# A change to a kernel

A Trainium2 kernel in raw Bass. Each change is traced through the code before it is run; then its result is given, and at the end why.

## The inputs

From the reference program:

~~~python
D_MODEL = 1024
BATCH = 1
SEQ = 512
DEPTH = 2
CHUNK = 64
Q_BLOCK = 128
N_A_LAYERS = DEPTH // 2
N_B_LAYERS = DEPTH - N_A_LAYERS
CONV_WIDTH = 31
D_FF = 4 * D_MODEL
N_HEADS = 8
QK_NOPE_DIM = 128
QK_ROPE_DIM = 64
QK_HEAD_DIM = QK_NOPE_DIM + QK_ROPE_DIM
V_HEAD_DIM = 128
Q_LORA_RANK = 384
KV_LORA_RANK = 256
ROPE_BASE = 10000.0
RMS_EPS = 1e-6
LN_EPS = 1e-5
DEPTH_2 = 1
DN_HEADS = 4
DN_HEAD_DIM = 128
DN_WIDTH = DN_HEADS * DN_HEAD_DIM
DN_QKV_WIDTH = 3 * DN_WIDTH
DN_CONV = 4
DN_CHUNK = 64
SWA_HEADS = 8
SWA_KV_HEADS = 2
SWA_HEAD_DIM = 64
SWA_GROUP = SWA_HEADS // SWA_KV_HEADS
SWA_WIDTH = SWA_HEADS * SWA_HEAD_DIM
SWA_KV_WIDTH = SWA_KV_HEADS * SWA_HEAD_DIM
WINDOW = 128
SWA_BLOCK = 128
REL_BUCKETS = 32
REL_MAX_DIST = 128
N_BRANCHES = 2
D_FF_2 = ((8 * D_MODEL // 3 + 255) // 256) * 256
D_IN = DN_QKV_WIDTH + DN_WIDTH + 2 * DN_HEADS + SWA_WIDTH + 2 * SWA_KV_WIDTH + N_BRANCHES * D_MODEL
EPS = 1e-6
_drawn_inputs = setup_inputs
def setup_inputs(seed=0):
    out = dict(first_inputs(seed))
    for name, value in second_inputs(seed + 1).items():
        if name != "x":
            out[name + "_2"] = value
    return out
def setup_inputs(seed=0):
    import zlib
    import numpy as np
    out = dict(_drawn_inputs(seed))
    spreads = {}
    factors = {'conv_b_pw1': 2.763,
     'conv_ln_b': 2.687,
     'mla_q_norm_g': 3.72,
     'attn_norm_2': 8.0,
     'dn_out_norm_2': 8.0,
     'swa_q_norm_2': 8.0,
     'swa_k_norm_2': 8.0,
     'swa_sinks_2': 200.0,
     'rel_bias_2': 23.291,
     'ffn_norm_2': 7.877}
    for name, (base, spread) in spreads.items():
        noise = np.random.default_rng([zlib.crc32(name.encode()), seed]).standard_normal(out[name].shape)
        drawn = base * np.exp(spread * noise) if base else spread * noise
        out[name] = __import__('jax').numpy.asarray(drawn.astype(out[name].dtype))
    for name, factor in factors.items():
        out[name] = (out[name] * factor).astype(out[name].dtype)
    return out
~~~

## The kernel

This version passes the check below. Parts that the changes do not touch are left out, as marked.

~~~python
import math
from contextlib import ExitStack
import concourse.bass as bass
from concourse import mybir
from concourse.alu_op_type import AluOpType as ALU
F32 = mybir.dt.float32
F32R = mybir.dt.float32r
ACT = mybir.ActivationFunctionType
AX_X = mybir.AxisListType.X
P = 128
SEQ = 512
TT = SEQ // P
# ... lines 13 to 24 left out
DN_H, DN_TAPS, DN_CH = 4, 4, 64
# ... lines 26 to 44 left out
for _name, _n in (("max", 8), ("neg_max", 8), ("row_sum", 8), ("sink_exp", 8),
                  ("ba", 8 * TT), ("beta", DN_H * TT), ("dt_in", DN_H * TT), ("decay", DN_H * TT),
                  ("soft", DN_H * TT), ("cum", DN_H * TT),                   ("beta_exp", DN_H * TT), ("rev_exp", DN_H * TT), ("a_log", DN_H), ("dt_bias", DN_H),
# ... lines 48 to 57 left out
    VEC[_name] = _at
    _at += _n
N_VEC = _at
START, WIDTH = {}, []
for _name, _w in (("pw1", [CW] * 8), ("pw2", [CW] * 4), ("ffn_0", [CW] * 32), ("latent", [CW] * 3),
                  ("uk", [512] * 4), ("uq", [768] * 6), ("uv", [512] * 4), ("wo", [CW] * 4),
                  ("ffn_1", [CW] * 32), ("sk", [CW]), ("sq", [CW] * 2), ("sv_ba", [DT * (P + 8)]),
                  ("qkv", [CW] * 6), ("z", [CW] * 2), ("side", [1536] * 8), ("gate0", [CW] * 4),
                  ("dn", [1024] * 4),
                  ("w_out", [CW] * 4), ("ffn_2", [CW] * 30 + [1536] * 4)):
    START[_name] = len(WIDTH)
    WIDTH += _w
N_CHUNK = len(WIDTH)
STAGES = ([("mix0_pre", 8, 8), ("ln", 8, 8), ("kv", 2, 2), ("q", 3, 3), ("attn2", 0, 8)]
# ... lines 72 to 78 stand in the diff
for _i, (_name, _n, _r) in enumerate(STAGES):
    STAGE_NO[_name], SQUARES0[_name], READS0[_name], SQUARES[_name] = _i, _a, _b, _n
    _a += _n
    _b += _r
    _banks = (6, 7) if _name in ("swa_k0", "swa_k1", "swa_q2", "swa_q3") else (4, 5)
    STAT_BANKS[_name] = _banks
    ROOTS_BEFORE[_name], READS_BEFORE[_name] = _last.get(_banks, (0, 0))
    _last[_banks] = (_i + 1, _b)
SPLIT0 = {}
_a = 0
for _name, _n in (("mix0_pre", 8), ("ln", 8), ("kv", 2), ("q", 3), ("heads", 8), ("attn2", 8), ("swa", 4), ("dn", 4)):
    SPLIT0[_name] = _a
    _a += _n
def runs(first, last, breaks=()):
# ... lines 93 to 100 left out
def build(nc, A, out):
    ctx = ExitStack()
    with ctx:
        def sb(name, shape, dt=F32):
            return ctx.enter_context(nc.sbuf_tensor(name, shape, dt))
        def sem(name):
# ... lines 107 to 115 left out
        Y = sb("Y", [P, DT, SEQ])
        Z = sb("Z", [P, 16, SEQ])
        E = sb("E", [P, 6, SEQ])
        SQ = sb("SQ", [P, 2, SEQ])
        NT = sb("NT", [P, 2, SEQ])
# ... lines 121 to 124 left out
        ps = ctx.enter_context(nc.psum_tensor("ps", [P, 8, SEQ], F32))
# ... lines 126 to 135 left out
        ident, ones, half_ones = map(const, ("ident", "ones", "half_ones"))
# ... lines 137 to 146 left out
        V = Z[:, 8:16, :].rearrange("p (t a) n -> p t (a n)", t=TT)
# ... lines 148 to 167 left out
        def by_head(t):
            return t.rearrange("p (h n) -> p h n", n=P)
        spread, row_exp, a_mat, a_turn = E[:, 0, :], E[:, 1, :], E[:, 2, :], Y[:, 5, :]
        level_mask = E[:, 0, :]
        qk, kbe = (E[:, 3, :], E[:, 4, :]), E[:, 5, :]
        state, turn_mask, junk = Y[:, 4, :], SQ[:, 0, :], SQ[:, 1, :]
        v_new = (Y[:, 2, :], Y[:, 3, :])
        state_w = (by_head(NT[:, 0, :]), by_head(Y[:, 0, :]))
        state_q = (by_head(NT[:, 1, :]), by_head(Y[:, 1, :]))
        swap = K[:, DN_CH:DN_CH + P]
        def own_rows(n):
            return slice(n % 2 * DN_CH, (n % 2 + 1) * DN_CH)
        def other_rows(n):
            return own_rows(n + 1)
        def tile_cols(t):
            return slice(t * P, (t + 1) * P)
# ... lines 184 to 187 left out
        def vb_u(t):
            return Z[:, 2 * DN_H:3 * DN_H, tile_cols(t)]
        inverse = (Y[:, 6, :], Y[:, 7, :])
        HALF = SEQ // 2
        TOK = (slice(0, HALF), slice(HALF, SEQ))
        sq_half = SQ[:, :, :].rearrange("p a (h n) -> p (a h) n", n=HALF)
        presum, PRE_SUMS = NT[:, 0, :], (6, 4, 6, 6, 6)
        LATENT_BANK = 6
        POST = (ps[:, 4, 0:HALF], ps[:, 5, 0:HALF])
        ROWS, KK, KQ, K_TOK, V_TOK, A_TURN, W_BANK, U_BANK = 5, 2, 3, 0, 1, 5, 0, 1
# ... lines 198 to 204 left out
        raw_loaded = [sem("raw_loaded_even"), sem("raw_loaded_odd")]
        hi_ready, lo_ready, chunk_done = sem("hi_ready"), sem("lo_ready"), sem("chunk_done")
        pair_free = [sem("pair_free_even"), sem("pair_free_odd")]
        ones_loaded, vecs_loaded, onehot_loaded = sem("ones_loaded"), sem("vecs_loaded"), sem("onehot_loaded")
        consts_loaded, x_loaded = sem("consts_loaded"), [sem(f"x_loaded_{i}") for i in range(DT // 2)]
        eps_ready, pads_zeroed, y_zeroed = sem("eps_ready"), sem("pads_zeroed"), sem("y_zeroed")
        dve_step, act_step = sem("dve_step"), sem("act_step")
        post_sq, post_added, evac_half, half_done, post_summed, post_root, scaled, resid_half = map(
            sem, ("post_sq", "post_added", "evac_half", "half_done", "post_summed", "post_root", "scaled",
                  "resid_half"))
        pre_hi, pre_lo, q_hi, q_lo, pre_sq, pre_added, pre_summed, pre_root = map(
            sem, ("pre_hi", "pre_lo", "q_hi", "q_lo", "pre_sq", "pre_added", "pre_summed", "pre_root"))
        squares_ready, squares_summed = sem("squares_ready"), sem("squares_summed")
        root_ready, root_read = sem("root_ready"), sem("root_read")
        split_hi, split_done = sem("split_hi"), sem("split_done")
        first_hi, first_lo, squares_added = sem("first_hi"), sem("first_lo"), sem("squares_added")
        out_hi, out_lo = sem("out_hi"), sem("out_lo")
        gate_ready, taps_done, conv_ready = sem("gate_ready"), sem("taps_done"), sem("conv_ready")
        diag_ready, pe_taps_done, products_scaled, products_added = map(
            sem, ("diag_ready", "pe_taps_done", "products_scaled", "products_added"))
        shift_summed, shift_ready, tile_shifted, products_shifted, rest_summed, rest_squared, var_ready, centred = map(
            sem, ("shift_summed", "shift_ready", "tile_shifted", "products_shifted", "rest_summed", "rest_squared", "var_ready",
                  "centred"))
        mean_ready, rest_centred = sem("mean_ready"), sem("rest_centred")
        hidden_sq, hidden_hi, hidden_ready = map(sem, ("hidden_sq", "hidden_hi", "hidden_ready"))
        out_stored = sem("out_stored")
        tables_loaded, rows_loaded = sem("tables_loaded"), sem("rows_loaded")
        rel_summed, rel_copied, rel_stored, bias_loaded, rel_ones = map(
            sem, ("rel_summed", "rel_copied", "rel_stored", "bias_loaded", "rel_ones"))
        rotated, roped = sem("rotated"), sem("roped")
        scores_ready, max_ready, probs_ready, probs_scaled, probs_turned, probs_back, pv_done = map(
            sem, ("scores_ready", "max_ready", "probs_ready", "probs_scaled", "probs_turned", "probs_back",
                  "pv_done"))
        slot_done, slot_free, z_free, dn_sq, dn_summed, dn_root, dn_normed = map(
            sem, ("slot_done", "slot_free", "z_free", "dn_sq", "dn_summed", "dn_root", "dn_normed"))
        ba_ready, softplus_in, softplus_out, decay_ready, decay_summed, decay_exps, beta_exp_ready = map(
            sem, ("ba_ready", "softplus_in", "softplus_out", "decay_ready", "decay_summed", "decay_exps",
                  "beta_exp_ready"))
        dn_taps_done, dn_silu_ready = sem("dn_taps_done"), sem("dn_silu_ready")
        spread_ready, rows_summed, products_ready, tokens_turned = map(
# ... lines 245 to 252 stand in the diff
        z_ready = sem("z_ready")
        gated_ready, merged_ready, side_gate, side_clamped, side_gated, branch_stored, branch_loaded = map(
            sem, ("gated_ready", "merged_ready", "side_gate", "side_clamped", "side_gated", "branch_stored",
                  "branch_loaded"))
        block = ctx.enter_context(nc.Block())
        def tap(k, j, h=0):
            if isinstance(h, int):
                return vec("w_dw", k * DT + 2 * h + j)
            return PV[:, bass.ds(h * 2 + (VEC["w_dw"] + k * DT + j), 1)]
        def shifted(k, j, h=0):
            t = 2 * h + j if isinstance(h, int) else h * 2 + j
            return U[:, t, k:k + SEQ] if isinstance(h, int) else U[:, bass.ds(t, 1), k:k + SEQ]
        def gated(eng, j, h=0):
# ... lines 266 to 284 left out
        def rs_pair(tok=slice(0, SEQ)):
# ... lines 286 to 288 left out
        def gate_and_value(c):
            banks = ps[:, pair(c):pair(c) + 2, :]
            if c < START["ffn_2"] + 2:
                return banks[:, :, 0:HALF], banks[:, :, HALF:SEQ]
            return banks[:, 0:1, :], banks[:, 1:2, :]
        def in_form(c, t):
            return t.rearrange("p (a n) -> p a n", n=HALF if c < START["ffn_2"] + 2 else SEQ)
        def gated_blocks():
            c0, k0 = START["ffn_2"], 0
# ... lines 298 to 301 left out
        def _(sp):
            def load(c, h=0):
                p, w = c % 2, WIDTH[c]
                if c >= 2:
                    sp.wait_ge(lo_ready, h * 2 + (c - 1))
# ... lines 307 to 310 left out
                sp.dma_start(dst, src).then_inc(raw_loaded[p], 16)
            n = CONST_COLS["ones"][1]
            for j in range(0, DT, 2):
                sp.dma_start(resid[:, j:j + 2, :], A["x"][:, j:j + 2, :]).then_inc(x_loaded[j // 2], 16)
            sp.wait_ge(x_loaded[1], 16)
            sp.dma_start(K[:, 0:n], A["consts"][:, 0:n]).then_inc(ones_loaded, 16)
            sp.dma_start(PV[:, :], A["vecs"]).then_inc(vecs_loaded, 16)
            load(0)
            load(1)
            sp.dma_start(K[:, n:N_CONST], A["consts"][:, n:N_CONST]).then_inc(consts_loaded, 16)
            sp.dma_start(small[0:BUCKETS, COLS["rel"][0]:COLS["rel"][1]], A["rel_bias"]).then_inc(rows_loaded, 16)
            for n in ("a_log", "dt_bias", "sinks"):
                sp.dma_start(cols(n), A[n].partition_broadcast(P)).then_inc(rows_loaded, 16)
            sp.dma_start(Z[:, 13:16, :], A["tables"]).then_inc(tables_loaded, 16)
            for c, n in runs(2, N_CHUNK, (START["pw2"] + 2, START["ffn_1"] + 4)
                              + tuple(range(START["ffn_0"] + 4, START["ffn_0"] + 5 + SW_H)) + tuple(range(START["side"] + 4, START["side"] + 13))):
                if START["side"] + 4 <= c < START["side"] + 12:
                    j = c - START["side"] - 4
                    emptied(sp, START["side"] + j)
# ... lines 330 to 336 stand in the diff
                            "t p n -> p t n")).then_inc(branch_loaded, 16)
                if c == START["pw2"] + 2:
                    sp.wait_ge(conv_ready, DT)
                    sp.dma_start(onehot, A["onehot"]).then_inc(onehot_loaded, 16)
                if START["ffn_0"] + 4 <= c < START["ffn_0"] + 4 + SW_H:
                    sp.wait_ge(rel_copied, 1)
                    i = c - START["ffn_0"] - 4
                    sp.dma_start(rel_scratch.ap()[i:i + 1], rel_rows[i:i + 1, :].unsqueeze(1).to_broadcast(
                        [1, P, RELW])).then_inc(rel_stored, 16)
                if c == START["ffn_1"] + 4:
                    sp.wait_ge(rel_stored, 16 * SW_H)
                    sp.wait_ge(resid_half, DT * (MIX1 + 1))
                    for h in range(SW_H):
                        src = bass.AP(rel_scratch, h * P * RELW + P - 1, [[RELW - 1, P], [1, 2 * P]])
                        sp.dma_start(bias[:, h, :], src).then_inc(bias_loaded, 16)
                if n > 3:
                    with sp.Fori(0, n // 2) as h:
# ... lines 354 to 360 left out
            for m in range(4):
                emptied(sp, N_CHUNK - 4 + m)
                sp.dma_start(out[:, 2 * m:2 * m + 2, :], resid[:, 2 * m:2 * m + 2, :]).then_inc(out_stored, 16)
            sp.wait_ge(out_stored, 64)
        @block.gpsimd
        def _(pool):
# ... lines 367 to 401 left out
                shift(j)
            rest(DT + 1)
            pool.wait_ge(mean_ready, 1)
            for j in range(DT // 2, DT):
                pool.tensor_tensor(Y[:, j, :], Y[:, j, :], RS[:, :], ALU.subtract).then_inc(rest_centred, 1)
            def out_rest():
                c = START["w_out"]
                p = c % 2
                pool.wait_ge(out_hi, 1)
                pool.wait_ge(chunk_done, c - 1)
                pool.tensor_tensor(wlo[:, p, 0:CW // 2], wraw[:, p, 0:CW // 2], whi[:, p, 0:CW // 2],
                                   ALU.subtract).then_inc(out_lo, 1)
                pool.wait_ge(hi_ready, c + 1)
# ... lines 415 to 421 stand in the diff
                    out_rest()
                    continue
                if n > 3:
                    with pool.Fori(0, n // 2) as h:
                        rest(c, h)
                        rest(c + 1, h)
                    if n % 2:
                        rest(c + n - 1)
                else:
                    for k in range(n):
                        rest(c + k)
        @block.scalar
        def _(act):
# ... lines 435 to 439 left out
            def head(c, h=0):
# ... lines 441 to 447 left out
                act.activation(whi[:, p, 0:w], wraw[:, p, 0:w], ACT.Copy).then_inc(hi_ready, 1)
# ... lines 449 to 465 left out
            def split_heads(name, dst, n=8, j0=0):
                for j in range(j0, j0 + n):
                    act.wait_ge(root_read, READS0[name] + j + 1)
                    act.activation(dst(j), NT[:, (SPLIT0[name] + j) % 2, :], ACT.Copy).then_inc(split_hi, 1)
            def root_table():
                act.preload_act_table_set("natural_log_exp_and_others")
            def boundary(i):
                last = LAST[i]
# ... lines 474 to 485 left out
                def high(s, j, half):
                    (name, at, hi, _), hi_sem, _, _ = pre_norms(i)[s]
                    act.wait_ge(resid_half, DT * i + DT // 2 * half + j // 2 + 1)
                    act.activation(hi[:, j, TOK[half]], resid[:, j, TOK[half]], ACT.Copy,
# ... lines 490 to 495 left out
                for m in range(2):
# ... lines 497 to 503 left out
                    if m == 0 and i == MIX0:
                        act.wait_ge(rel_summed, 1)
                        act.activation(rel_rows, ps[0:SW_H, 6, 0:RELW], ACT.Copy).then_inc(rel_copied, 1)
# ... lines 507 to 543 left out
            def first_weights(c, half):
                w = slice(half * CW // 2, (half + 1) * CW // 2)
                if half == 0:
                    act.wait_ge(raw_loaded[c], 16)
                return act.activation(whi[:, c, w], wraw[:, c, w], ACT.Copy)
# ... lines 549 to 560 left out
            def tap_weights(j, h=0):
                if not isinstance(h, int) or j + 2 * h >= 2:
                    act.wait_ge(pe_taps_done, h * 2 + (j - 1))
                for k in range(PE_TAPS):
                    ins = act.activation(diag[j % 2][k], ident, ACT.Copy, scale=tap(k, j, h))
# ... lines 566 to 572 left out
            def conv_products(j, h=0):
                gated(act, j, h)
                for i in range(POOL_TAPS):
# ... lines 576 to 581 left out
                    act.activation(product[i].unsqueeze(1), src.unsqueeze(1) if isinstance(h, int) else src, ACT.Copy,
# ... lines 583 to 585 left out
            for i in range(LAST_TAPS):
                act.activation(last_diag[i], ident, ACT.Copy, scale=tap(PE_TAPS + POOL_TAPS + i, 1, DT // 2 - 1))
# ... lines 588 to 599 left out
            for j in range(2):
                tap_weights(j, DT // 2 - 1)
                if j:
                    act.wait_ge(shift_summed, 1)
                    step(act.activation(ps[:, SHIFT, :], ps[:, SHIFT, :], ACT.Copy, scale=1.0 / P))
                    act.activation(RS[:, :], ps[:, SHIFT, :], ACT.Copy).then_inc(shift_ready, 1)
# ... lines 606 to 617 left out
            act.activation(RS[:, :], ps[:, REST_MEAN, :], ACT.Copy, scale=1.0 / D).then_inc(mean_ready, 1)
# ... lines 619 to 622 left out
            for j in range(DT):
# ... lines 624 to 628 left out
                act.activation(hh[:, j, :], NT[:, (base + j) % 2, :], ACT.Copy).then_inc(split_hi, 1)
# ... lines 630 to 658 left out
            def copy_pair(c, dst):
                multiplied(act, c)
                act.activation(dst, ps[:, pair(c):pair(c) + 2, :], ACT.Copy).then_inc(pair_free[c % 2], 1)
            pre_root_of(FFN0)
            c0 = START["latent"]
# ... lines 664 to 688 left out
            for m in range(6):
                copy_pair(START["uq"] + m, (SQ[:, :, :], rope_raw)[m] if m < 2 else Y[:, 2 * m - 4:2 * m - 2, :])
                head(START["uq"] + m + 2)
            act.wait_ge(roped, 5)
            for m in range(4):
                c = START["uv"] + m
                multiplied(act, c)
                act.activation(V[:, :, m * 256:(m + 1) * 256],
                               ps[:, pair(c):pair(c) + 2, :].rearrange("p b (t n) -> p (b t) n", n=256),
                               ACT.Copy).then_inc(pair_free[c % 2], 1)
# ... lines 699 to 702 left out
            def attend(n_keys, scale, group, dst):
                def back(it):
# ... lines 705 to 708 left out
                    act.activation(SQ[:, it % 2, 0:nk], ps[:, TURN[it % 2], 0:nk], ACT.Copy).then_inc(probs_back, 1)
                def output(g):
                    act.wait_ge(pv_done, group * (g + 1))
                    act.activation(dst(g), ps[:, OUTPUT[g % 2], :], ACT.Copy).then_inc(split_hi, 1)
# ... lines 713 to 749 left out
            act.activation(sv_tok.rearrange("p (b t n) -> p b t n", t=2, n=P), sv_ba[:, :, :, 0:P],
                           ACT.Copy).then_inc(pair_free[c % 2], 1)
# ... lines 752 to 759 left out
            def decays():
                act.wait_ge(decay_summed, 1)
                act.activation(cols("cum"), ps[:, STAT, 0:16], ACT.Copy)
# ... lines 763 to 774 left out
            def unit_back(u):
# ... lines 776 to 778 left out
                act.activation(unit_halves(SQ[:, u % 2, :], u), unit_halves(ps[:, UNIT_TURN, :], u),
                               ACT.Copy).then_inc(probs_back, 1)
            def unit_output(j):
                act.wait_ge(pv_done, UNIT0 + 4 * (j + 1))
                act.activation(hh[:, 4 + j, :], ps[:, UNIT_OUT, :], ACT.Copy).then_inc(split_hi, 1)
            def z_copy(s):
# ... lines 785 to 789 left out
                act.activation(Z[:, s, :], ps[:, slot_bank(s), :], ACT.Copy).then_inc(
# ... lines 791 to 834 left out
            def copy_out(n):
                r = other_rows(n)
                act.wait_ge(o_ready, n + 1)
                act.activation(out_tile(n // 2)[r], by_head(ps[r, WS, :]), ACT.Copy).then_inc(o_copied, 1)
            def norm_out(t):
# ... lines 840 to 847 left out
                for h in range(DN_H):
                    ins = act.activation(out_tile(t)[:, h, :], out_tile(t)[:, h, :], ACT.Copy,
# ... lines 850 to 856 left out
            for t in range(TT):
                par = t % 2
                act.wait_ge(rows_summed, t + 1)
                c0 = COLS["state_decay"][0] + 8 * par
# ... lines 861 to 865 left out
                act.activation(qk[par], qk[par], ACT.Exp).then_inc(decays_ready, 1)
                act.wait_ge(tokens_turned, t + 1)
                for h in range(DN_H):
                    k, hp = DN_H * t + h, slice(h * P, (h + 1) * P)
                    act.activation(kbe[:, hp], ps[:, K_TOK, hp], ACT.Copy, scale=col("beta_exp", k))
                    act.activation(k_rev(t)[:, h, :], ps[:, K_TOK, hp], ACT.Copy, scale=col("rev_exp", k))
                    ins = act.activation(vb_u(t)[:, h, :], ps[:, V_TOK, hp], ACT.Copy, scale=col("beta", k))
                ins.then_inc(tok_ready, 1)
                if t:
                    copy_out(2 * t - 2)
                act.wait_ge(a_turned, t + 1)
                act.activation(a_turn, ps[:, A_TURN, :], ACT.Copy).then_inc(at_ready, 1)
                if t:
                    copy_out(2 * t - 1)
                side_sigmoid(2 * t)
                head(START["side"] + 2 * t + 2)
# ... lines 882 to 890 stand in the diff
            norm_out(TT - 1)
            act.activation(Z[:, 12:16, :], Z[:, 12:16, :], ACT.Silu).then_inc(z_ready, 1)
            def merge_gates(m):
                c = START["gate0"] + m
                multiplied(act, c)
                act.activation(Z[:, 4 + 2 * m:6 + 2 * m, :], ps[:, pair(c):pair(c) + 2, :],
                               ACT.Sigmoid).then_inc(pair_free[c % 2], 1)
                head(c + 2)
            def out_weights():
                c = START["w_out"]
                p = c % 2
                act.wait_ge(raw_loaded[p], 16 * (c // 2 + 1))
                act.activation(whi[:, p, 0:CW // 2], wraw[:, p, 0:CW // 2], ACT.Copy).then_inc(out_hi, 1)
                act.activation(whi[:, p, CW // 2:CW], wraw[:, p, CW // 2:CW], ACT.Copy).then_inc(hi_ready, 1)
            merge_gates(0)
            for i in range(DN_H):
                act.wait_ge(gated_ready, i + 1)
                act.activation(hh[:, 4 + i, :], ps[:, OUT_TURN + i, :], ACT.Copy).then_inc(split_hi, 1)
# ... lines 909 to 911 left out
            for m in range(4):
# ... lines 913 to 919 left out
                act.activation(xh[:, 2 * m:2 * m + 2, :], ps[:, pair(c):pair(c) + 2, :], ACT.Copy).then_inc(merged_hi, 1)
# ... lines 921 to 923 left out
            def out_boundary():
                last = LAST[OUT]
# ... lines 926 to 931 left out
                def high(j, half):
                    added(j // 2, half)
                    act.activation(hi[:, j, TOK[half]], resid[:, j, TOK[half]], ACT.Copy,
# ... lines 935 to 938 left out
                for m in range(2):
                    head(last - 1 + m)
                    added(m, 0)
                    pre_square(m, slice(0, SEQ))
# ... lines 943 to 957 left out
            head(START["ffn_2"] + 2)
            for c0, n, k0 in gated_blocks():
                for j in range(n):
# ... lines 961 to 964 left out
                    if c > START["ffn_2"]:
                        head(c + 2)
                    act.wait_ge(hidden_raw, k0 + j + 1)
                    act.activation(in_form(c, hh[:, j, :]), value, ACT.Copy).then_inc(hidden_hi, 1)
# ... lines 969 to 972 left out
        def _(dve):
# ... lines 974 to 1000 left out
            def weights_low(c):
                p, w = c % 2, WIDTH[c]
                dve.wait_ge(hi_ready, c + 1)
                dve.wait_ge(lo_ready, c)
                multiplied(dve, c - 2)
                dve.tensor_tensor(wlo[:, p, 0:w], wraw[:, p, 0:w], whi[:, p, 0:w], ALU.subtract).then_inc(lo_ready, 1)
            def boundary(i, full, evacuate):
                last = LAST[i]
# ... lines 1009 to 1028 left out
                for m in range(2):
                    multiplied(dve, last - 3 + m)
                    full(m).then_inc(pair_free[(last - 3 + m) % 2], 1)
                    if m:
                        weights_low(last)
# ... lines 1034 to 1056 left out
                weights_low(last + 1)
# ... lines 1058 to 1070 left out
                weights_low(last + 2)
# ... lines 1072 to 1090 left out
                for half in range(2):
                    dve.wait_ge(pre_sq, DT * i + DT // 2 * (half + 1))
                    for n in (4, 2, 1):
# ... lines 1094 to 1097 left out
                        if (n, half, i) == (4, 0, FFN0):
                            weights_low(last + 3)
# ... lines 1100 to 1113 left out
            def between_splits(j):
                if j == 0:
                    first_weights_low(0, slice(0, CW // 2), lambda: dve.wait_ge(first_hi, 1), first_lo)
                if j == 3:
                    first_weights_low(0, slice(CW // 2, CW), lambda: dve.wait_ge(hi_ready, 1), lo_ready)
            norm_split("mix0_pre", lambda j: resid[:, j, :], lambda j: vec("mix_pre", j),
                       lambda j: xh[:, j, :], lambda j: xl[:, j, :], between=between_splits)
            first_weights_low(1, slice(0, CW), lambda: dve.wait_ge(hi_ready, 2), lo_ready)
# ... lines 1122 to 1222 left out
            def mix_boundary(i):
                def full(m):
                    c = LAST[i] - 3 + m
# ... lines 1226 to 1231 left out
                def half_of(m, half):
                    c = LAST[i] - 3 + m
# ... lines 1234 to 1296 left out
            normed_halves(START["latent"], E[:, 0:2, :])
            normed_halves(START["latent"] + 1, E[:, 2:4, :])
            norm_split("kv", lambda j: E[:, j, :], lambda j: vec("kv_norm", j), lambda j: xh[:, j, :],
                       lambda j: xl[:, j, :], 2)
            normed_pair(START["latent"] + 2, E[:, 4:6, :], LATENT_BANK)
            norm_split("q", lambda j: E[:, 3 + j, :], lambda j: vec("q_norm", j), lambda j: xh[:, 2 + j, :],
                       lambda j: xl[:, 2 + j, :], 3,
                       ahead_of_last_low=lambda: weights_low(START["uq"]))
# ... lines 1305 to 1317 left out
            rope(0, E[:, 2, :], [(E[0:ROPE, 4, :], slice(0, ROPE)), (E[ROPE:P, 5, :], slice(ROPE, P))])
            for r in range(4):
                rope(r + 1, SQ[:, r, :] if r < 2 else rope_raw[:, r - 2, :], [(E[:, r, :], slice(0, P))])
# ... lines 1321 to 1358 left out
            attend(lambda n: (n % 4 + 1) * P, 4, "heads")
# ... lines 1360 to 1369 left out
            def all_tiles(name):
                return cols(name).unsqueeze(1).to_broadcast([P, TT, DN_H])
# ... lines 1372 to 1376 left out
            def key_norm(i):
                take_root(f"swa_k{i}")
                rt = STAT_BANKS[f"swa_k{i}"][1]
                up, down = Y[:, 4 + 2 * i, :], Y[:, 5 + 2 * i, :]
                dve.memset(down[0:SW_D, :], 0.0)
                step(dve.scalar_tensor_tensor(out=down[SW_D:P, :], in0=up[SW_D:P, :], scalar=vec("swa_k")[SW_D:P, :],
                                              in1=ps[SW_D:P, rt, :], op0=ALU.mult, op1=ALU.mult))
                step(dve.scalar_tensor_tensor(out=up[0:SW_D, :], in0=up[0:SW_D, :], scalar=vec("swa_k")[0:SW_D, :],
                                              in1=ps[0:SW_D, rt, :], op0=ALU.mult, op1=ALU.mult))
                dve.memset(up[SW_D:P, :], 0.0).then_inc(root_read, 1)
# ... lines 1387 to 1468 left out
                if s + 1 < SLOTS:
                    unit_begin(s + 1)
                if s == 2:
                    dve.wait_ge(decay_exps, 1)
                    dve.tensor_tensor(cols("beta_exp"), cum_exp, cols("beta"), ALU.mult).then_inc(beta_exp_ready, 1)
            def spread_decay(t):
                k0 = COLS["decay"][0] + DN_H * t
                dve.tensor_copy(by_head(spread), small[:, k0:k0 + DN_H].unsqueeze(2)
                                .to_broadcast([P, DN_H, P])).then_inc(spread_ready, 1)
            spread_decay(0)
            unit_low(3)
            dve.wait_ge(consts_loaded, 16)
            dve.wait_ge(dn_normed, 2 * DN_H)
# ... lines 1482 to 1487 stand in the diff
            def new_state(n):
                dve.wait_ge(sum_ready, n + 1)
                for h in range(DN_H):
                    hp = slice(h * P, (h + 1) * P)
                    ins = dve.scalar_tensor_tensor(out=state[:, hp], in0=state[:, hp],
                                                   scalar=col("state_decay", n // 2 % 2 * 8 + 2 * h + n % 2),
                                                   in1=ps[:, STATE, hp], op0=ALU.mult, op1=ALU.add)
                ins.then_inc(state_ready, 1)
            def decayed_queries(t):
                dve.scalar_tensor_tensor(out=state_q[t % 2], in0=out_tile(t),
                                         scalar=float(P) ** -0.5, in1=by_head(row_exp), op0=ALU.mult,
                                         op1=ALU.mult).then_inc(qe_ready, 1)
            def halves(t):
# ... lines 1501 to 1511 left out
            for t in range(TT):
                par = t % 2
                tok = slice(t * P, (t + 1) * P)
# ... lines 1515 to 1518 left out
                for h in range(DN_H):
                    hp = slice(h * P, (h + 1) * P)
                    dve.scalar_tensor_tensor(out=a_mat[:, hp], in0=ps[:, ROWS, hp], scalar=col("cum", DN_H * t + h),
                                             in1=const("decay_mask"), op0=ALU.subtract, op1=ALU.add)
                    ins = dve.scalar_tensor_tensor(out=qk[par][:, hp], in0=ps[:, ROWS, hp],
# ... lines 1524 to 1530 left out
                for h in range(DN_H):
                    hp = slice(h * P, (h + 1) * P)
# ... lines 1533 to 1535 left out
                dve.scalar_tensor_tensor(out=qk[par], in0=ps[:, KQ, :], scalar=float(P) ** -0.5, in1=qk[par],
# ... lines 1537 to 1540 left out
                step(dve.tensor_tensor(by_head(level_mask), by_head(a_mat), bcast_heads(const("inv_mask")[:, 0:P]),
                                       ALU.mult))
                dve.tensor_tensor(Y[:, 6:8, 0:HALF].rearrange("p g (h n) -> p g h n", n=P),
                                  ident.unsqueeze(1).unsqueeze(1).to_broadcast([P, 2, 2, P]),
                                  level_mask.rearrange("p (g h n) -> p g h n", g=2, n=P), ALU.subtract)
                dve.wait_ge(at_ready, t + 1)
                step(dve.tensor_tensor(by_head(turn_mask), by_head(ps[:, A_TURN, :]), bcast_heads(const("first_mask_t")),
                                       ALU.mult))
                dve.tensor_tensor(Y[:, 6:8, HALF:SEQ].rearrange("p g (h n) -> p g h n", n=P),
                                  ident.unsqueeze(1).unsqueeze(1).to_broadcast([P, 2, 2, P]),
                                  turn_mask.rearrange("p (g h n) -> p g h n", g=2, n=P), ALU.subtract).then_inc(level_t, 2)
# ... lines 1552 to 1554 left out
                for lv in range(1, 6):
                    mask = const("inv_mask")[:, lv * P:(lv + 1) * P].unsqueeze(1).to_broadcast([P, 2, P])
                    for g in range(2):
                        hs = slice(g * HALF, (g + 1) * HALF)
                        dve.wait_ge(level_p, 10 * t + 2 * lv + g - 1)
                        dve.tensor_tensor(halves(level_mask[:, hs]), halves(ps[:, LEVEL_P[g], 0:HALF]), mask,
                                          ALU.mult).then_inc(level_m, 1)
                    if lv == 5:
                        clamp_gate(2 * t + 1)
                    for g in range(2):
                        dve.wait_ge(level_qr, 10 * t + 2 * lv + g - 1)
                        part = slice(0 if lv < 5 else HALF, SEQ)
                        dve.tensor_tensor(inverse[g][:, part], inverse[g][:, part], ps[:, LEVEL_QR[g], part],
                                          ALU.subtract).then_inc(level_t, 1)
# ... lines 1569 to 1578 left out
                dve.wait_ge(level_t, 12 * (t + 1))
            branch_term(2 * TT - 1)
            for n in (2 * TT - 2, 2 * TT - 1):
# ... lines 1582 to 1611 left out
            def out_boundary():
                last = LAST[OUT]
# ... lines 1614 to 1630 left out
                weights_low(last)
# ... lines 1632 to 1636 left out
                weights_low(last + 1)
                add_half(3, 1)
                weights_low(last + 2)
# ... lines 1640 to 1642 left out
                    dve.wait_ge(pre_sq, DT * OUT + 4 + 2 * half)
                    for n in (4, 2, 1):
                        ins = dve.tensor_tensor(Z[:, 0:n, TOK[half]], Z[:, 0:n, TOK[half]], Z[:, n:2 * n, TOK[half]],
                                                ALU.add)
                        if n > 1:
                            step(ins)
                    ins.then_inc(pre_added, 1)
            out_boundary()
            dve.wait_ge(pre_root, OUT + 1)
            for c0, n, k0 in gated_blocks():
                for j in range(n):
                    c = c0 + j
                    gate, value = gate_and_value(c)
                    root, scaled_value = in_form(c, RS[:, :]), in_form(c, Z[:, 2 + c % 2, :])
# ... lines 1657 to 1662 stand in the diff
                    dve.tensor_tensor(in_form(c, hl[:, j, :]), value, in_form(c, hh[:, j, :]),
                                      ALU.subtract).then_inc(pair_free[c % 2], 1)
                for m in range(4):
                    add_output(c0 + n + m, m)
        @block.tensor
        def _(pe):
            def stats(stage, weights=ones, tiles=None):
                n, base = SQUARES[stage], SQUARES0[stage]
                tiles = tiles or range(n)
                if ROOTS_BEFORE[stage] and tiles[0] == 0:
                    pe.wait_ge(root_ready, ROOTS_BEFORE[stage])
                for j in tiles:
                    pe.wait_ge(squares_ready, base + j + 1)
                    pe.matmul(ps[:, STAT_BANKS[stage][0], :], weights, SQ[:, (base + j) % 2, :], start=j == 0,
# ... lines 1677 to 1683 left out
            def project(c, hi, lo, h=0, k_tiles=DT, k0=0, need=None, second=None, second_need=None,
# ... lines 1685 to 1691 left out
                for n, k in order:
# ... lines 1693 to 1702 left out
                    w = slice(k * 2 * P + n * P, k * 2 * P + (n + 1) * P)
# ... lines 1704 to 1707 left out
            def project_half(c, half, hi, lo, need=None, second=None, second_need=None, midway=None):
# ... lines 1709 to 1713 left out
                for n, k in order:
# ... lines 1715 to 1722 left out
                    w = slice(k * 2 * P + n * P, k * 2 * P + (n + 1) * P)
# ... lines 1724 to 1728 left out
                elif c in LAST or c + 1 in LAST:
# ... lines 1730 to 1740 left out
            def boundary(i, hi, lo):
                last = LAST[i]
# ... lines 1743 to 1764 left out
            def project_tokens(c, k_tiles, n_out, need=None, hooks={}):
# ... lines 1766 to 1768 left out
                for t in range(TT):
# ... lines 1770 to 1855 left out
            c = START["latent"]
# ... lines 1857 to 1859 left out
            def turn_rope(r):
                if r == 0:
                    emptied(pe, START["uq"])
                if r == 2:
                    emptied(pe, START["uq"] + 1)
# ... lines 1865 to 1877 left out
            for m in range(6):
                project(START["uq"] + m, xh, xl, k_tiles=3, k0=2, need=operand("q") if m == 0 else None,
# ... lines 1880 to 1920 left out
            def mla_score(n, bank):
                h, i = n // 4, n % 4
                q, nk = slice(i * P, (i + 1) * P), (i + 1) * P
                pe.matmul(bank[:, 0:nk], Y[:, h, q], Z[:, h, 0:nk], start=True, stop=False)
                return pe.matmul(bank[:, 0:nk], E[:, h // 2, q], E[:, 4 + h % 2, 0:nk], start=False, stop=True)
            attend(lambda n: (n % 4 + 1) * P, 4, "heads", mla_score,
                   lambda n, bank: (bank[:, (n % 4) * P:(n % 4 + 1) * P],
                                    lambda j: V[:, j, (n // 4) * P:(n // 4 + 1) * P]))
            project(START["wo"], hh, hl, need=operand("heads"), paired=False)
# ... lines 1930 to 1932 left out
            def unit_scores(u):
# ... lines 1934 to 1936 left out
                keys = slice(max(i - 1, 0) * P, (i + 1) * P)
# ... lines 1938 to 1941 left out
            def unit_turn(u):
# ... lines 1943 to 1945 left out
                for h in range(2):
                    for b in range(unit_keys(u) // P):
                        at = slice((2 * h + b) * P, (2 * h + b + 1) * P)
# ... lines 1949 to 1973 left out
            heads = [(h, slice(h * P, (h + 1) * P)) for h in range(DN_H)]
            def rows(t):
# ... lines 1976 to 1978 left out
                if t:
                    pe.wait_ge(at_ready, t)
                if t > 1:
                    pe.wait_ge(state_ready, 2 * t - 2)
                for h, hp in heads:
                    ins = pe.matmul(ps[:, ROWS, hp], spread[:, hp], const("tri"), start=True, stop=True)
                ins.then_inc(rows_summed, 1)
            def slot(s, hooks):
# ... lines 1987 to 2001 left out
                for m in range(3 * DT):
# ... lines 2003 to 2005 left out
                    w = slice((m // 3 * 2 + n) * P, (m // 3 * 2 + n + 1) * P)
# ... lines 2007 to 2058 left out
                        if r == 24 and j:
                            emptied(pe, c - 1)
                        if r == 24 and j == 0:
                            pe.wait_ge(split_done, SPLIT0["swa"] + 4)
                        k, w0, bank, last, k0 = r // 3 - 8, 1024, SIDE_TERM, 35, 4
                        hi, lo = hh, hl
                    wt, xt = passes(hi, lo, whi, wlo)[r % 3]
                    ins = pe.matmul(ps[:, bank, :], wt[:, p, w0 + k * P:w0 + (k + 1) * P], xt[:, k0 + k, :],
                                    start=r in (0, 24), stop=r == last)
                    if r == 23:
                        ins.then_inc(side_gate, 1)
                    if r == 35:
                        ins.then_inc(chunk_done, 1)
                side_at[0] += n
# ... lines 2073 to 2079 stand in the diff
                    pe.wait_ge(o_copied, n)
                for h, hp in heads:
                    pe.matmul(ps[other_rows(n), WS, hp], state_q[par][:, h, e * DN_CH:(e + 1) * DN_CH],
                              state[:, hp], start=h == 0, stop=False)
                    ins = pe.matmul(ps[own_rows(n), WS, hp], state_w[par][:, h, e * DN_CH:(e + 1) * DN_CH],
                                    state[:, hp], start=True, stop=True)
                ins.then_inc(ws_ready, 1)
            def chunk_out(n):
                t = n // 2
                if n % 2 == 0:
                    pe.wait_ge(qk_ready, t + 1)
                    if n:
                        pe.wait_ge(row_exp_ready, min(t + 2, TT))
                else:
                    pe.wait_ge(at_ready, min((n + 3) // 2, TT))
                pe.wait_ge(new_ready, n + 1)
                for h, hp in heads:
                    ins = pe.matmul(ps[:, STATE, hp], k_rev(t)[:, h, :], v_new[n % 2][:, hp], start=True, stop=True)
                ins.then_inc(sum_ready, 1)
                for h, hp in heads:
                    cs = slice(h * P + n % 2 * DN_CH, h * P + (n % 2 + 1) * DN_CH)
# ... lines 2101 to 2103 left out
            for t in range(TT):
                par = t % 2
                tok = slice(t * P, (t + 1) * P)
                if t:
                    rows(t)
                    with_state(2 * t - 2)
                    pe.wait_ge(level_t, 12 * t)
                for h, hp in heads:
                    pe.matmul(ps[:, KK, hp], Z[:, DN_H + h, tok], Z[:, DN_H + h, tok], start=True, stop=True)
                for h, hp in heads:
                    ins = pe.matmul(ps[:, KQ, hp], Z[:, DN_H + h, tok], Z[:, h, tok], start=True, stop=True)
                ins.then_inc(products_ready, 1)
                if t == 0:
                    emptied(pe, START["z"] + 1)
                    pe.wait_ge(dn_silu_ready, 6)
                for h, hp in heads:
                    pe.transpose(ps[:, K_TOK, hp], Z[:, DN_H + h, tok], ident)
                for h, hp in heads:
                    ins = pe.transpose(ps[:, V_TOK, hp], Z[:, 2 * DN_H + h, tok], ident)
                ins.then_inc(tokens_turned, 1)
                side(6)
                if t:
                    chunk_out(2 * t - 2)
                side(6)
                pe.wait_ge(a_ready, t + 1)
                if t:
                    pe.wait_ge(state_ready, 2 * t - 1)
                for h, hp in heads:
                    ins = pe.transpose(ps[:, A_TURN, hp], a_mat[:, hp], ident)
                ins.then_inc(a_turned, 1)
                if t:
                    with_state(2 * t - 1)
                side(8)
                if t:
                    chunk_out(2 * t - 1)
                pe.wait_ge(qk_ready, t + 1)
                for lv in range(1, 6):
                    if lv == 1:
                        pe.wait_ge(at_ready, t + 1)
                        pe.wait_ge(tok_ready, t + 1)
                    side(4 if lv in (1, 5) else 5)
                    for g in range(2):
                        pe.wait_ge(level_t, 12 * t + 2 * lv + g - 1)
                        for i in range(2):
                            hp = slice((2 * g + i) * P, (2 * g + i + 1) * P)
                            ip = slice(i * P, (i + 1) * P)
                            ins = pe.matmul(ps[:, LEVEL_P[g], ip], a_turn[:, hp], inverse[g][:, ip],
                                            start=True, stop=True)
                        ins.then_inc(level_p, 1)
                    side(4 if lv in (1, 5) else 5)
                    for g in range(2):
                        pe.wait_ge(level_m, 10 * t + 2 * lv + g - 1)
                        for i in range(2):
                            hp = slice((2 * g + i) * P, (2 * g + i + 1) * P)
                            ip, up = slice(i * P, (i + 1) * P), slice(HALF + i * P, HALF + (i + 1) * P)
                            if lv < 5:
                                pe.matmul(ps[:, LEVEL_QR[g], ip], inverse[g][:, up], level_mask[:, hp],
                                          start=True, stop=True)
                            ins = pe.matmul(ps[:, LEVEL_QR[g], up], level_mask[:, hp], inverse[g][:, up],
                                            start=True, stop=True)
                        ins.then_inc(level_qr, 1)
                side(6)
                for h, hp in heads:
# ... lines 2167 to 2175 stand in the diff
                    pe.wait_ge(state_ready, 2 * TT)
                for t in range(TT):
                    ins = pe.matmul(ps[:, OUT_TURN + h, tile_cols(t)], out_tile(t)[:, h, :], swap, start=True, stop=True)
                ins.then_inc(out_turned, 1)
            with_state(2 * TT - 2)
            c = START["gate0"]
            project(c, xh, xl, hooks={(0, 4): lambda: chunk_out(2 * TT - 2), (1, 0): lambda: with_state(2 * TT - 1),
                                      (1, 4): lambda: chunk_out(2 * TT - 1)})
            project(c + 1, xh, xl, hooks={(0, 7): lambda: turn_out(0), (1, 1): lambda: turn_out(1),
                                          (1, 3): lambda: turn_out(2), (1, 5): lambda: turn_out(3)})
            project(c + 2, xh, xl)
            project(c + 3, xh, xl)
            for m in range(4):
                project(START["dn"] + m, hh, hl, k_tiles=4, k0=4, need=operand("dn") if m == 0 else None)
            c = START["w_out"]
# ... lines 2191 to 2216 left out
def pack(inputs):
# ... lines 2218 to 2229 left out
    for name, w, n in (("pw2", a["conv_w_pw2"][0], 4), ("wo", a["mla_w_o"][0], 4), ("w_out", a["w_out_2"][0], 4),
# ... lines 2231 to 2240 left out
    c = START["latent"]
# ... lines 2242 to 2245 left out
    c, w = START["uq"], a["mla_w_uq"][0].reshape(Q_LORA, NH, QKD)
# ... lines 2247 to 2268 left out
    c, t0 = START["ffn_2"], 0
# ... lines 2270 to 2339 left out
~~~

## The check

Each version is built for the chip and then run in the instruction-level simulator with its race detector on. The run must end, and the outputs must be finite and agree with the reference within bounds. A version can fail by a data race, a semaphore race, a deadlock, NaN or inf, wrong values, a read of memory that it has not written, or a refusal by the build. The simulator fills memory that was never written with NaN and refuses most reads of bytes that still belong to an earlier tile.

## Change 1, to the kernel above

~~~diff
--- before.py
+++ after.py
@@ -72,7 +72,7 @@
           + [(f"swa_{n}", 1, 1) for n in ("k0", "q0", "k1", "q1", "q2", "q3")])
 MIX0, FFN0, MIX1, FFN1, OUT = range(5)
 LAST = (START["ffn_0"] - 1, START["latent"] - 1, START["ffn_1"] - 1, START["sk"] - 1, START["ffn_2"] - 1)
-BY_DVE = {c + i for c in LAST for i in range(3)} | {START["latent"] + 2, START["uq"]}
+BY_DVE = {c + i for c in LAST for i in range(3)} | {START["latent"] + 2, START["uq"], START["ffn_2"] + 2}
 STAGE_NO, SQUARES0, READS0, SQUARES, STAT_BANKS, ROOTS_BEFORE, READS_BEFORE = {}, {}, {}, {}, {}, {}, {}
 _a = _b = 0
 _last = {}
@@ -245,8 +245,8 @@
             sem, ("spread_ready", "rows_summed", "products_ready", "tokens_turned"))
         row_exp_ready, diffs_ready, decays_ready, a_ready, qk_ready, qe_ready, tok_ready = map(
             sem, ("row_exp_ready", "diffs_ready", "decays_ready", "a_ready", "qk_ready", "qe_ready", "tok_ready"))
-        a_turned, at_ready, level_p, level_m, level_qr, level_t, wu_ready, wu_copied = map(
-            sem, ("a_turned", "at_ready", "level_p", "level_m", "level_qr", "level_t", "wu_ready", "wu_copied"))
+        a_turned, at_ready, level_p, level_m, level_qr, level_t, w_ready, w_copied, u_ready, u_copied = map(
+            sem, ("a_turned", "at_ready", "level_p", "level_m", "level_qr", "level_t", "w_ready", "w_copied", "u_ready", "u_copied"))
         ws_ready, new_ready, sum_ready, o_ready, o_copied, state_ready, out_scaled, out_turned = map(
             sem, ("ws_ready", "new_ready", "sum_ready", "o_ready", "o_copied", "state_ready", "out_scaled", "out_turned"))
         merged_hi, gate_scaled, hidden_raw = map(sem, ("merged_hi", "gate_scaled", "hidden_raw"))
@@ -330,7 +330,7 @@
                     sp.dma_start(branch_scratch.ap()[j], RS[:, :]).then_inc(branch_stored, 16)
                 if c == START["side"] + 12:
                     sp.wait_ge(branch_stored, 16 * DT)
-                    sp.wait_ge(wu_copied, TT)
+                    sp.wait_ge(u_copied, TT)
                     sp.wait_ge(o_copied, 2 * TT)
                     for m in range(DT // 2):
                         sp.dma_start(branch_pair[m], branch_scratch.ap()[2 * m:2 * m + 2].rearrange(
@@ -415,7 +415,7 @@
                 pool.tensor_tensor(wlo[:, p, CW // 2:CW], wraw[:, p, CW // 2:CW], whi[:, p, CW // 2:CW],
                                    ALU.subtract).then_inc(lo_ready, 1)
             for c, n in runs(DT + 2, N_CHUNK, [c + i for c in LAST for i in (0, 3)] +
-                             [START["uq"] + 1, START["w_out"], START["w_out"] + 1]):
+                             [START["uq"] + 1, START["w_out"], START["w_out"] + 1, START["ffn_2"] + 3]):
                 if c in BY_DVE:
                     continue
                 if c == START["w_out"]:
@@ -882,9 +882,10 @@
                 if t:
                     norm_out(t - 1)
                 side_sigmoid(2 * t + 1)
-                act.wait_ge(wu_ready, t + 1)
-                act.activation(state_w[par], by_head(ps[:, W_BANK, :]), ACT.Copy)
-                act.activation(vb_u(t), by_head(ps[:, U_BANK, :]), ACT.Copy).then_inc(wu_copied, 1)
+                act.wait_ge(w_ready, t + 1)
+                act.activation(state_w[par], by_head(ps[:, W_BANK, :]), ACT.Copy).then_inc(w_copied, 1)
+                act.wait_ge(u_ready, t + 1)
+                act.activation(vb_u(t), by_head(ps[:, U_BANK, :]), ACT.Copy).then_inc(u_copied, 1)
             head(START["side"] + 2 * TT + 1)
             copy_out(2 * TT - 2)
             copy_out(2 * TT - 1)
@@ -1482,6 +1483,8 @@
             ident_h = bcast_heads(ident)
             def new_values(n):
                 r = own_rows(n)
+                if n % 2 == 0:
+                    dve.wait_ge(u_copied, n // 2 + 1)
                 dve.wait_ge(ws_ready, n + 1)
                 dve.tensor_tensor(by_head(v_new[n % 2][r, :]), vb_u(n // 2)[r], by_head(ps[r, WS, :]),
                                   ALU.subtract).then_inc(new_ready, 1)
@@ -1657,6 +1660,8 @@
                     multiplied(dve, c)
                     dve.tensor_tensor(gate, gate, root, ALU.mult)
                     dve.tensor_tensor(scaled_value, value, root, ALU.mult).then_inc(gate_scaled, 1)
+                    if c == START["ffn_2"]:
+                        weights_low(c + 2)
                     dve.wait_ge(gate_ready, DT + k0 + j + 1)
                     dve.tensor_tensor(value, scaled_value, gate, ALU.mult).then_inc(hidden_raw, 1)
                     dve.wait_ge(hidden_hi, k0 + j + 1)
@@ -2073,7 +2078,7 @@
             def with_state(n):
                 e, par = n % 2, n // 2 % 2
                 if e == 0:
-                    pe.wait_ge(wu_copied, n // 2 + 1)
+                    pe.wait_ge(w_copied, n // 2 + 1)
                     pe.wait_ge(qe_ready, n // 2 + 1)
                 if n:
                     pe.wait_ge(state_ready, n)
@@ -2167,9 +2172,12 @@
                     if h % 2 == 0:
                         pe.wait_ge(level_t, 12 * t + 11 + h // 2)
                     up = slice(HALF + h % 2 * P, HALF + (h % 2 + 1) * P)
-                    pe.matmul(ps[:, W_BANK, hp], kbe[:, hp], inverse[h // 2][:, up], start=True, stop=True)
+                    ins = pe.matmul(ps[:, W_BANK, hp], kbe[:, hp], inverse[h // 2][:, up], start=True, stop=True)
+                ins.then_inc(w_ready, 1)
+                for h, hp in heads:
+                    up = slice(HALF + h % 2 * P, HALF + (h % 2 + 1) * P)
                     ins = pe.matmul(ps[:, U_BANK, hp], inverse[h // 2][:, up], vb_u(t)[:, h, :], start=True, stop=True)
-                ins.then_inc(wu_ready, 1)
+                ins.then_inc(u_ready, 1)
             def turn_out(h):
                 if h == 0:
                     pe.wait_ge(out_scaled, TT)
~~~

### Trace

1. The hunks in order.
 - `BY_DVE` gains `START["ffn_2"] + 2`: the low half of that chunk moves from Pool to the vector queue.
 - Semaphores `wu_ready, wu_copied` become `w_ready, w_copied, u_ready, u_copied`: two more semaphores.
 - SP: the wait before the branch loads becomes `u_copied, TT`.
 - Pool: `runs` gains a break at `START["ffn_2"] + 3`.
 - ScalarE: the W and U copies each get their own wait and increment.
 - VectorE: `new_values` waits on `u_copied` for even n.
 - VectorE: `weights_low(c + 2)` inside the gated loop at c = ffn_2.
 - TensorE: `with_state` waits on `w_copied`.
 - TensorE: W matmuls (bank 0) for four heads, then U matmuls (bank 1) for four heads.

2. Old names. The printed uses of `wu_*` are the SP wait, the ScalarE pair, the `with_state` wait and the TensorE increment; all are replaced. The left-out lines belong to the passing version, and whether one names `wu_copied` cannot be read. The names listed come to about 140, against the 256 on the core in the Trainium skill's overview, of which some are reserved, so two more should fit.

3. TensorE, tile t. Before: per head, `if h % 2 == 0: wait level_t 12t+11+h//2`, then W and U. After: the waits at h = 0 and h = 2 stay in the W loop, reaching 12t+11 and 12t+12. The U loop runs after both, so `inverse[0]` and `inverse[1]` are both final. `ip`/`up` are recomputed per head in the U loop, the same slice. `ins.then_inc(w_ready, 1)` attaches to the last W matmul; matmuls complete in program order, so one increment covers four. `u_ready` likewise. Counts: t+1 after tile t for each, matching the waits on ScalarE.

4. Does ScalarE reading W bank 0 collide with TensorE's U writes? `W_BANK, U_BANK = 0, 1`: different banks, so overlap is allowed. `K_TOK, V_TOK = 0, 1` share them. The next writer of bank 0 is the K_TOK transpose of tile t+1. Before it, TensorE runs `rows(t+1)`, then `with_state(2t)`, which waits `w_copied >= t+1`. So bank 0 is drained by then.

5. Bank 1: the next writer is the V_TOK transpose of tile t+1. Previously `with_state(2t)` waited `wu_copied`, which followed the U copy. Now TensorE only waits `w_copied` there. Is there another order between ScalarE's U copy of tile t and the transposes to `ps[:, V_TOK, hp]`? TensorE's printed sequence for tile t+1: `rows(t+1)` waits `at_ready`, t+1 and, for t+1 > 1, `state_ready` 2t; `with_state(2t)` waits `w_copied`, `qe_ready` t+1, `state_ready` 2t, and for some n `o_copied`; then `pe.wait_ge(level_t, 12 * (t+1))`; KK and KQ matmuls; for t == 0 only, more waits; K_TOK transposes; V_TOK transposes; `tokens_turned`. For tile 0 to 1: `at_ready` 1 comes from ScalarE before the U copy. `qe_ready` 1 comes from the vector queue's `decayed_queries(0)`, whose call site is left out. `level_t` 12 comes from the vector queue in tile 0, before the U matmuls. `o_copied` in `with_state` is for chunk outputs before n, all issued earlier on ScalarE than the U copy of tile t: copy_out(2t-1) precedes `side_sigmoid(2t)`. None of these is after the U copy.

6. Can a vector-side wait carry it? `new_values(n)` now waits `u_copied` t+1 for n = 2t, but TensorE consumes `new_ready` in `chunk_out(2t)`, which sits after the transposes and `side(6)`. `state_ready` 2t+1 also comes later (`state_ready, 2 * (t+1) - 1` before A_TURN). `rows(t+1)` writes bank 5 after `at_ready`, nothing from the U copy. Does `decayed_queries(t)` follow something after the U copy? It reads `out_tile` and `row_exp`, signals `qe_ready`, and needs neither W nor U; if it sat behind `new_values(2t)` on the vector queue, that would need `ws_ready` 2t+1, which TensorE gives only in `with_state(2t)` after its `qe_ready` wait, a cycle in the passing code. So `qe_ready` t+1 precedes `new_values(2t)`, and it cannot carry the U copy of tile t. The same reasoning rules out any vector wait depending on `ws_ready`. The left-out lines 2073 to 2079 are printed in the diff almost whole: after `if n:` stands the `state_ready` wait and then `o_copied`, n. For n = 2t, `o_copied >= 2t` covers copy_out through 2t-1, before the U copy.

7. What separates them in time: after the last U matmul of tile t, TensorE issues rows (4 matmuls), with_state (8), KK (4), KQ (4), K transposes (4), then V transposes. ScalarE waits `u_ready` and copies 512 fp32 columns from PSUM, around half a microsecond. The timing may well not overlap, but the check has a race detector that judges ordering. TensorE's write into bank 1 after a ScalarE read of bank 1, with no semaphore path, is write-after-read without order. The Trainium skill's PSUM page says engines touching the same bank and quadrant must be guarded by semaphore, and that two of them there at the same time raise an error.

8. Is there a transitive path through SP or Pool, `side(...)` for instance? `side` comes after the V transposes in tile t+1 (`side(6)` after `tokens_turned`), and the last `side(6)` of tile t precedes the U matmuls. Its waits on chunk readiness therefore do not fall between. `spread_ready` for `rows(t+1)`, in the left-out lines 1976 to 1978, comes from `spread_decay`; its later call sites are left out. It writes E[:, 0], which is also `level_mask`, so it follows the level work of tile t. Would it wait on ScalarE's U copy? Nothing printed says so, and in the passing code the `wu_copied` waits printed are only TensorE's and SP's.

9. `vb_u(t)` itself: the U copy writes Z slots 8–11 for tile t's columns, read by U matmuls; `u_ready` orders it. `new_values` reads it; `u_copied` is waited at even n, and odd n follows on the same queue. `state_w[par]` written before `w_copied`, read by `with_state`. `kbe` for tile t+1 is rewritten on ScalarE after its `w_ready` wait. SP's `u_copied, TT` implies the W copies too, being earlier on ScalarE's queue.

10. `weights_low(ffn_2 + 2)`: waits `hi_ready` c+3, `lo_ready` c+2, `multiplied(c)`. `head(ffn_2 + 2)` is issued by ScalarE before the gated loop, so `hi_ready` arrives. `multiplied(dve, c)` was already met. `runs` breaks at ffn_2+3, and LAST[OUT]+3 = ffn_2+2 already breaks, so Pool sees a run of one and skips it. The `lo_ready` wait puts this increment after the earlier ones. This closes with no stall.

11. Weighing: the level, W and vb_u orders hold, the moved low half holds, and no cycle appears. The fault left is bank 1: for t = 1 to 3 the V_TOK transposes lost the wait that put them after ScalarE's read of U_BANK. The forecast is a data race on PSUM bank 1, which the detector should meet at tile 1, unless a left-out wait orders it.

Verdict before the run: it fails with a data race (chance of passing: 14 in 100).

### Result

The version failed with a data race.

~~~text
PsumBankConflict: PSUM bank conflict (core 0): PE WRITE(ps) and the earlier Activation READ(ps) both use PSUM bank 1, partitions 0-31, and nothing orders them: the earlier instruction is Activation instruction #772 and engine PE is only synchronized with Activation instructions through #771.
Prior Instruction I-2888 : ACT Activation wait:S[u_ready]>=1 out=[dt.float32@Z_set+4096:[[8192, 128], [512, 4], [1, 128]]] in=[dt.float32@ps_set+512:[[4096, 128], [1, 512]], 0, 1, 0] func=ActivationFunctionType.Copy  update:S[u_copied]++1
Current Instruction I-12876 :  PE Matmult out=[dt.float32@ps_set+512:[[4096, 128], [1, 128]]] in=[dt.float32@K_set:[[1856, 128], [1, 128]], dt.float32@Z_set+4224:[[8192, 128], [1, 128]]] start_tensor_calc=True stop_tensor_calc=True is_transpose=True tile_size=(128, 128) tile_position=(0, 0) 
~~~

## Trying a fix

Steps 5, 7 and 11 found this fault. The prior Activation #772, I-2888, is tile 0's U copy reading bank 1; I-12876 is tile 1's first V_TOK transpose writing it. TensorE is synchronized only through #771, so it must wait for `u_copied` before those transposes.

~~~diff
--- before.py
+++ after.py
@@ -2124,4 +2124,6 @@
                 for h, hp in heads:
                     pe.transpose(ps[:, K_TOK, hp], Z[:, DN_H + h, tok], ident)
+                if t:
+                    pe.wait_ge(u_copied, t)
                 for h, hp in heads:
                     ins = pe.transpose(ps[:, V_TOK, hp], Z[:, 2 * DN_H + h, tok], ident)
~~~

For t = 1 to 3 the wait puts every V_TOK write after the previous tile's U read. Count t needs only `u_ready` t, which TensorE has already issued, so no cycle appears. After tile 3, `chunk_out(2 * TT - 2)` waits for `new_ready`, behind `u_copied` TT, before the second half of the first gate projection. The remaining risks are an earlier bank 1 write there, left-out level lines and the moved low half at `ffn_2 + 2`. Chance of passing: 88 in 100.

The patched version passed the check.

The run confirms that the wait removes the conflict; the patched version was not run on a chip. It cures the fault, keeps the W/U split and gives up only the forbidden bank 1 overlap. No printed line shows another place to mend. "needs only `u_ready` t" is false: ScalarE also waits for `w_ready` first, which TensorE has issued by then too. That later writers of bank 1 are covered rests partly on left-out lines. The moved low half was not tested alone.

## Why change 1 failed

The rule that decides the case comes from the message and the Trainium skill's PSUM page: two engines on one bank and quadrant need a semaphore between them. Before the change, `wu_copied`, raised after the U copy and awaited in `with_state`, covered both banks. That page says a real overlap raises an error and mostly gives the reader wrong data. Whether the two overlap on a chip was not measured.

The trace in hindsight. The forecast was right, and by the right cause. Step 5 decided it: it listed TensorE's printed waits from the U copy of tile t to the V_TOK transposes of tile t+1 and found none that comes after that copy, with `qe_ready` left to step 6 and `spread_ready` to step 8. Step 6 ruled out `qe_ready` by showing that the other placement would be a cycle. Step 3 slips in one detail, since it names `ip` beside `up`, and the printed U loop recomputes only `up`. Step 6 calls lines 2073 to 2079 left out and printed "almost whole"; the diff prints all seven, and the `o_copied` wait is printed just after them, in the kernel. Its reading of those waits holds. Steps 6 and 8 rested partly on left-out lines, the call sites of `decayed_queries` and the later `spread_decay`; the message settles that doubt. Steps 2, 4 and 10 also leaned on unprinted lines; the patched version keeps those hunks and passed the check as a whole.

To carry over. When one semaphore that covered two PSUM banks is split in two, find the next writer of each bank and check that its write is ordered after that bank's copy, by a wait on the bank's own semaphore or on one that is raised only after it; a wait kept for the earlier copy does not cover the later one.
